# A change to a kernel

A Trainium2 kernel in raw Bass. Each change is traced through the code before it is run; then its result is given, and at the end why.

## The inputs

From the reference program:

~~~python
D_MODEL = 1024
BATCH = 1
SEQ = 256
DEPTH = 2
DEC_BATCH = 8
DEC_SEQ = 8
PAST_LEN = 2048
PAGE_SIZE = 128
ROPE_THETA = 500000.0
RMS_EPS = 1e-6
Q_BLOCK = 128
D_FF = 2816
H_A = 8
DH_A = 64
W_A = H_A * DH_A
LORA_W = 32
LORA_A = 32
LORA_G = 96
GN_EPS = 64e-5
A_COLS = 3 * W_A + LORA_W + LORA_A + LORA_G
H_B = 8
DH_B = 64
W_B = H_B * DH_B
DILATED_GROUPS = ((128, 1), (512, 4), (2048, 16))
N_GROUPS_B = len(DILATED_GROUPS)
WIN_MAX = max(w for w, _ in DILATED_GROUPS)
ROT_B = DH_B // 4
B_COLS = (N_GROUPS_B + 2) * W_B
H_C = 8
DNOPE = 64
DROPE = 32
DV = 64
Q_LORA = 384
KV_LORA = 256
W_C = H_C * DV
C_COLS = Q_LORA + KV_LORA + DROPE
N_BRANCH = 3
GATE_COLS = N_BRANCH * D_MODEL
IN_COLS = A_COLS + B_COLS + C_COLS + GATE_COLS
kernel_name = 'hybrid_rwkv7_dilated_mla_decode_step'
~~~

The reference program's inputs, by name, type and shape:

~~~text
x_prompt: float32 [1, 256, 1024]
x_sample: float32 [8, 8, 1024]
cache_mla_ckv: float32 [2, 160, 128, 256]
cache_mla_krope: float32 [2, 160, 128, 32]
cache_swa_k: float32 [2, 8, 2048, 8, 64]
cache_swa_v: float32 [2, 8, 2048, 8, 64]
state_rwkv_wkv: float32 [2, 8, 8, 64, 64]
state_rwkv_shift: float32 [2, 8, 1696]
page_table: int32 [8, 16]
w_in: float32 [2, 1024, 8000]
b_gate: float32 [2, 3072]
w_branch_a: float32 [2, 512, 1024]
w_branch_b: float32 [2, 512, 1024]
w_branch_c: float32 [2, 512, 1024]
w_out: float32 [2, 1024, 1024]
a_mu: float32 [2, 1696]
a_w0: float32 [2, 512]
a_w2: float32 [2, 32, 512]
a_a0: float32 [2, 512]
a_a2: float32 [2, 32, 512]
a_g2: float32 [2, 96, 512]
a_kk: float32 [2, 512]
a_ka: float32 [2, 512]
a_rk: float32 [2, 8, 64]
a_ln_w: float32 [2, 512]
a_ln_b: float32 [2, 512]
c_q_norm: float32 [2, 384]
c_q_up: float32 [2, 384, 768]
c_kv_norm: float32 [2, 256]
c_kv_up: float32 [2, 256, 1024]
f1_wg: float32 [2, 1024, 2816]
f1_wu: float32 [2, 1024, 2816]
f1_wd: float32 [2, 2816, 1024]
f2_wg: float32 [2, 1024, 2816]
f2_wu: float32 [2, 1024, 2816]
f2_wd: float32 [2, 2816, 1024]
n_f1_pre: float32 [2, 1024]
n_f1_post: float32 [2, 1024]
n_mix_pre: float32 [2, 1024]
n_mix_post: float32 [2, 1024]
n_f2_pre: float32 [2, 1024]
n_f2_post: float32 [2, 1024]
~~~

## The kernel

This version passes the check below. Parts that the changes do not touch are left out, as marked.

~~~python
from contextlib import ExitStack
import numpy as np
import concourse.bass as bass
from concourse import mybir
F32 = mybir.dt.float32
I32 = mybir.dt.int32
ALU = mybir.AluOpType
ACT = mybir.ActivationFunctionType
AX = mybir.AxisListType.X
P = 128
D_MODEL, DEPTH, D_FF = 1024, 2, 2816
SEQ, NB, TS, PAST, PAGE, N_POOL = 256, 8, 8, 2048, 128, 160
NS = NB * TS
T = SEQ + NS
KD, KF = D_MODEL // P, D_FF // P
H, DH = 8, 64
W_A = H * DH
A_COLS, B_COLS, C_COLS = 3 * W_A + 160, 5 * W_A, 672
Q_LORA, KV_LORA, DROPE, DNOPE = 384, 256, 32, 64
# ... lines 20 to 28 left out
SW_PARTS = (4, 4, 2)
# ... lines 30 to 49 left out
def constants():
    c = np.zeros((P, NCONST), np.float32)
    def put(name, a):
        at, w = CONST[name]
# ... lines 54 to 71 left out
    both = lambda a: np.concatenate([a, a]) * 1.0
# ... lines 73 to 106 left out
    for g, (w, d) in enumerate(GROUPS_B):
        ok = (jq >= n) & ((jq - n) % d == 0)
        m[:, SW_OWN + g * TS:SW_OWN + (g + 1) * TS] = np.where(ok, 0.0, NEG)
# ... lines 110 to 128 left out
    for i in range(40):
        depth = KD if i // 8 % 2 == 0 else 4
        if step < depth:
            return i, step, depth
        step -= depth
    return 40, 0, KD
# ... lines 135 to 140 stand in the diff
DEAL_AT["heads"] = DEAL_AT["units"] + 6 * DEAL_UNIT + DEAL_ROPE
DEAL_AT["ml"] = DEAL_AT["heads"] + 8 * DEAL_HEAD + 2
def complete(steps, kind):
    return sum(tile_of(i)[0] == kind for i in range(dealt(min(steps, N_DEAL))[0]))
SWK, SWV = SW_TILES * W_A, SW_TILES * W_A
def weight_units(io):
# ... lines 147 to 160 left out
    for n, br in enumerate("abc"):
        for u in (2 * n, 2 * n + 1):
            out.append((("pg", u), [cols(io["w_in"], KD, CG + 512 * u, CG + 512 * u + 512)]))
        out.append((("br", br), [cols(io["w_branch_" + br], 4, 0, D_MODEL)]))
# ... lines 165 to 169 left out
    slot, last, before, turn = [], {}, [], 0
# ... lines 171 to 177 left out
        elif name[0] in ("br", "wo"):
# ... lines 179 to 197 left out
def build(nc, io):
    SCB, SCC = DH ** -0.5, (DNOPE + DROPE) ** -0.5
    with ExitStack() as ctx:
# ... lines 201 to 213 left out
        gc = cut_(ys, 0, KD, T)
        ya, yb, yc = [v.rearrange("p (k t) -> p k t", k=4) for v in (ya, yb, yc_flat)]
        lora = sb("lora", 2 * W_A)
        sml = sb("sml", 16)
# ... lines 218 to 223 left out
        ps = ctx.enter_context(nc.psum_tensor("ps", [P, 8, 512], F32))
# ... lines 225 to 229 left out
        def cut(buf, at, a, b, rows=P):
# ... lines 231 to 258 left out
        PBc = cut(reg, 0, 3, C_COLS)
# ... lines 260 to 279 left out
        kvup = [reg[:, 6624:6624 + 1024], lora[:, :]]
# ... lines 281 to 284 left out
        ckvT = cut(reg, 16448, 3, T)
        rt2 = big[:, 2560:2560 + 512]
        olT = reg[:, 7648:7648 + 1024].rearrange("p (c h t) -> p c h t", c=2, h=H)
        QRz = reg[:, 2016:2016 + 2048].rearrange("p (i b n) -> p i b n", i=4, b=NB)
        PnL = ring[0:NS, 11928:11928 + NS]
        PTl = ring[0:NS, 11992:11992 + NS]
        Pown = ring[0:NS, 12056:12056 + TS]
        kr_at = [(big, 3072, big, 5120, big, 7168), (ring, 0, ring, 2048, ring, 4096), (reg, 8672, reg, 10720, reg, 12768), (reg, 13280, ring, 9088, ring, 11136)]
        KRc = [[cut(b0, at0, 8, KV_LORA), cut(b1, at1, 8, KV_LORA)] for b0, at0, b1, at1, _, _ in kr_at]
        KRr = [buf[:, at:at + 512] for _, _, _, _, buf, at in kr_at]
        QL = reg[:, 15328:15328 + 1024].rearrange("p (c b n) -> p c b n", c=2, b=NB)
        KTl = [buf[:, at:at + 2048].rearrange("p (s c k) -> p s c k", s=2, c=2) for buf, at in ((big, 0), (ring, 4608))]
        KRT = [ring[:, 6656 + 512 * i:7168 + 512 * i] for i in range(2)]
        Pl = big[:, 2048:2048 + 1024]
# ... lines 299 to 306 left out
        s_kr = [sem(f"pages_in_{i}") for i in range(4)]
# ... lines 308 to 310 left out
        S = {n: sem(n) for n in STEPS}
        per_layer = [s_dve, s_par, s_sml, s_out, s_state, s_wkv, s_shin, s_shout] + s_vw + s_kw + s_slot + list(S.values())
        units = weight_units(io)
        slot_of, before = weight_slots(units)
        uidx = {name: i for i, (name, _) in enumerate(units)}
        def landed(name):
            i = uidx[name]
            return s_slot[slot_of[i]], 16 * sum(len(units[j][1]) for j in range(i + 1) if slot_of[j] == slot_of[i])
# ... lines 319 to 325 left out
        def wslot(name, k, n, at=0):
            o = slot_of[uidx[name]] * SLOT + at
            return ring[:, o:o + k * n].rearrange("p (k n) -> p k n", k=k)
        def latent_out(e):
            return (S["lt_dve"], e // 2 + 1) if e % 2 else (S["lt_act"], e // 2 + 1)
        def evicted(n, e):
            b, a = n // 2, n % 2
            i = e - 9 * b - 4 * a - 1
            return KRT[b % 2] if i < 0 else KTl[n % 2][:, i % 2, i // 2, :]
# ... lines 335 to 348 left out
        def window(cache, l, b, part):
            src = lay(cache, l)[:, b].rearrange("a (p r) n -> p (a r) n", r=16)
# ... lines 351 to 361 left out
        def values(sp, l, b):
            if b >= 2:
                sp.wait_ge(S["sw_pv"], b - 1)
            for i, n in enumerate(SW_PARTS):
                dst = Vw[b % 2][:, 4 * i:4 * i + n, :]
                if i == 2:
                    dst = ring[:, 5120 * (b % 2) + 4096:5120 * (b % 2) + 5120]
                sp.dma_start(dst, window(io["cache_swa_v"], l, b, i)).then_inc(s_vw[b % 2], 16)
# ... lines 370 to 383 left out
        def attention_rest(sp, l):
# ... lines 385 to 388 left out
            def query_up(i):
                src = lay(io["c_q_up"], l)[:, i // 2 * P:i // 2 * P + P, i % 2 * 384:i % 2 * 384 + 384]
# ... lines 391 to 459 left out
        def _(pool):
            with pool.Fori(0, DEPTH) as l:
# ... lines 462 to 464 left out
                for b in range(NB):
                    for n in ("k", "v"):
# ... lines 467 to 470 left out
                        src = lay(io["cache_swa_" + n], l)[:, b, TS:PAST].rearrange("a r n -> (a r n)")
# ... lines 472 to 475 left out
                for b in range(NB):
# ... lines 477 to 485 left out
                    src = io["cache_mla_krope"].rearrange("l n (s r) c -> (l n s) (r c)", s=8)
                    pool.indirect_dma_start(out=KRr[b % 4], out_offset=None, in_=src, in_offset=rows_of(0)).then_inc(s_kr[b % 4], 16)
                    src = io["cache_mla_ckv"].rearrange("l n (s r) c -> (l n s) (r c)", s=16)
# ... lines 489 to 493 left out
        def _(pe):
            pe.wait_ge(s_once, ONCE)
            def mm(out, lhsT, rhs, first=True, last=True):
                return pe.matmul(out, lhsT, rhs, start=first, stop=last, skip_group_check=True)
            def tr(out, in_, rows=P):
                return pe.transpose(out, in_, ident[0:rows, 0:rows])
# ... lines 500 to 565 left out
                        u = ("br", "ab"[tile // 8])
# ... lines 567 to 727 left out
            def outputs(g):
                t, bank, i = chunk(g), 5 if g == 4 else 4, g % 2
# ... lines 730 to 774 left out
            def prompt(base, scores, rows, count, cap):
                def values(n):
                    hd, r0 = n % H, 64 * (n % 2)
                    pe.wait_ge(S["prompt_pt"], base + n + 1)
                    if n >= 2:
                        pe.wait_ge(S["prompt_y"], base + n - 1)
                    for i in range(n // H + 1):
                        q = mm(ps[r0:r0 + 64, 5, P * (n % 2):P * (n % 2) + P], rows[:, i, hd * 64:hd * 64 + 64], PTp[n % 2][:, i, :], i == 0, i == n // H)
                    q.then_inc(S["prompt_o"], 1)
# ... lines 784 to 797 left out
            def sw_prompt():
                pe.wait_ge(S["qk_ev"], 16)
                pe.wait_ge(S["roots"], ROOTS["y"])
                def scores(n):
                    t, hd = n // H, n % H
                    r0 = 64 * (hd % 2)
                    if n >= 2:
                        pe.wait_ge(S["prompt_s"], n - 1)
                    for g in range(3):
                        col = (n % 2) * 1024 + g * 256
                        o = ps[:, col // 512, col % 512:col % 512 + (t + 1) * P]
                        q = mm(o, qT[r0:r0 + 64, 4 * g + hd // 2, t * P:t * P + P], kT[r0:r0 + 64, hd // 2, 0:(t + 1) * P])
                    q.then_inc(S["prompt_mm"], 1)
                prompt(0, scores, PBv, DEAL_SW, DEAL_AT["lat"])
            def sw_sample():
# ... lines 813 to 818 left out
                q.then_inc(S["ckvT"], 1)
                def transposes(n):
                    b, part = n // 3, n % 3
                    pe.wait_ge(s_kw[part], 16 * (b + 1))
                    for c in range(4):
                        if c >= 2:
                            pe.wait_ge(S["kt_act"], 3 * n + c - 1)
                        elif n:
                            pe.wait_ge(S["kt_act" if c == 0 else "kt_dve"], 3 * n if c == 0 else n)
                        for t in range(SW_PARTS[part]):
                            q = tr(ps[:, 4 + c % 2, t * P:t * P + P], Kw[:, 4 * part + t, c * P:c * P + P])
                        q.then_inc(S["kt_T"], 1)
                def scores(n):
                    b, part = n // 3, n % 3
                    if n == 0:
                        pe.wait_ge(S["ckvT_ev"], 1)
                    if part == 0 and b:
                        pe.wait_ge(S["sw_masked"], b)
                    pe.wait_ge(S["kt_act"], 3 * n + 3)
                    pe.wait_ge(S["kt_dve"], n + 1)
                    kt, nt = KTw[n % 2], SW_PARTS[part]
                    tail = lambda c, a: kt[:, c, 0:nt * P].rearrange("p (t k) -> p t k", t=nt)[:, :, a:P]
                    o = lambda c, bank, at, w: ps[32 * c:32 * c + 2 * TS, bank, at:at + w]
                    if part < 2:
                        for c in range(4):
                            mm(o(c, part, 0, 512), Qbd[:, b, 2, c, :], kt[:, c, :])
                        for c in range(4):
                            mm(o(c, 2, P * part, P), Qbd[:, b, 1, c, :], tail(c, 96))
                        for c in range(4):
                            q = mm(o(c, 3, 32 * part, 32), Qbd[:, b, 0, c, :], tail(c, 120))
                    else:
                        for c in range(4):
                            mm(o(c, 2, 2 * P, 2 * P), Qbd[:, b, 1, c, :], kt[:, c, 0:2 * P])
                        for c in range(4):
                            mm(o(c, 3, 64, 64), Qbd[:, b, 0, c, :], tail(c, 96))
                        for g in range(3):
                            for c in range(4):
                                q = mm(o(c, 3, P + g * TS, TS), Qbd[:, b, g, c, :], kT[:, c, SEQ + TS * b:SEQ + TS * b + TS])
                    q.then_inc(S["sw_mm"], 1)
                def shares(b, r):
                    if r == 0:
                        pe.wait_ge(S["sw_p"], b + 1)
                        if b:
                            pe.wait_ge(S["sw_pt"], 3 * b)
                    elif r == 1:
                        if b:
                            pe.wait_ge(S["sws_done"], b)
                    else:
                        pe.wait_ge(S["sw_pt"], 3 * b + 1)
                    for t in range(4 * r, min(4 * r + 4, SW_TILES)):
                        at = t * P if t < 8 else SW_G1 + 2 * P + (t - 8) * P
                        q = tr(ps[:, 6 + r % 2, (t % 4) * P:(t % 4) * P + P], Sw[b % 2][:, at:at + P])
                    if r == 2:
                        q = tr(ps[0:NS, 6, 2 * P:3 * P], PnF)
                    q.then_inc(S["sw_PT"], 1)
                def values(b):
                    pe.wait_ge(S["sw_pt"], 3 * b + 3)
                    pe.wait_ge(s_vw[b % 2], 48 * (b // 2 + 1))
                    o = lambda c: ps[32 * c:32 * c + 2 * TS, 7, 0:P]
                    for t in range(SW_TILES):
                        for c in range(4):
                            mm(o(c), PTw[:, t, 32 * c:32 * c + 2 * TS], Vw[b % 2][:, t, c * P:c * P + P], t == 0, False)
                    for c in range(4):
                        q = mm(o(c), PTn[:, 32 * c:32 * c + 2 * TS], PBv[0:NS, 2, c * P:c * P + P], False, True)
                    q.then_inc(S["sw_pv"], 1)
                def by_channel(b):
                    pe.wait_ge(S["sw_own"], b + 1)
                    tr(ps[:, 7, P:2 * P], Ow).then_inc(S["sw_y"], 1)
                transposes(0)
                for n in range(3 * NB + 6):
                    b, part = n // 3, n % 3
# ... lines 890 to 902 left out
            def latent_prep():
# ... lines 904 to 937 left out
                for hd in range(H):
                    for c in range(2):
                        q = tr(ps[:, 1 + hd // 2, (hd % 2) * 256 + c * P:(hd % 2) * 256 + c * P + P], kvup[c][:, hd * P:hd * P + P])
# ... lines 941 to 943 left out
                for hd in range(H):
                    if hd >= 2:
                        pe.wait_ge(S["qcT_ev"], hd - 1)
                    for i, t0, rows in TOK_TILES:
                        q = tr(ps[0:96, (5, 0)[hd % 2], t0:t0 + rows], qrow[0:rows, i, hd * 96:hd * 96 + 96], rows)
# ... lines 949 to 952 left out
                for hd in range(H):
                    for c in range(2):
                        q = mm(ps[:, 1 + c, NS * hd:NS * hd + NS], kvT[:, hd, c * P:c * P + P], qcT[0:64, hd, SEQ:T])
                q.then_inc(S["ql"], 1)
                deal(2)
            def ml_prompt():
                pe.wait_ge(S["kv_ev"], 3)
                pe.wait_ge(S["prep_ev"], 2)
                pe.wait_ge(S["ql_ev"], 1)
                def scores(n):
                    t, hd = n // H, n % H
                    if n >= 2:
                        pe.wait_ge(S["prompt_s"], 2 * H + n - 1)
# ... lines 966 to 971 stand in the diff
                pe.wait_ge(S["gate"], 24)
                pe.wait_ge(S["br_ev"], 2 * KD)
# ... lines 974 to 1020 stand in the diff
                        pe.wait_ge(S["ml_p"], b + 1)
                    if b or r:
                        pe.wait_ge(S["ml_pt"], 2 * b + r)
                    for u in range(4):
                        q = tr(ps[:, 6, u * P:u * P + P], Pl[:, (4 * r + u) * P:(4 * r + u) * P + P])
                    if r:
# ... lines 1027 to 1072 stand in the diff
                    u = ("wo", m // 4)
                    pe.wait_ge(*landed(u))
                    if m >= 4:
                        pe.wait_ge(S["down_y"], DOWN0["mix"] + m - 3)
                    w = wslot(u, KD, 512)
                    for k in range(KD):
# ... lines 1079 to 1099 left out
        def _(act):
            act.wait_ge(s_once, ONCE)
            def root(tag, v, src, eps=None):
                act.activation(v, src, ACT.Ln, **({} if eps is None else {"bias": C("eps")[:, eps:eps + 1]})).then_inc(S["logs"], 1)
                act.wait_ge(S["logs"], ROOTS[tag])
                act.activation(v, v, ACT.Exp, scale=-0.5).then_inc(S["roots"], 1)
# ... lines 1106 to 1110 left out
            def square_x(tag, f=None):
                if not f:
                    logs_table()
                for k in range(KD):
                    if f:
                        act.wait_ge(S["x_" + f], k + 1)
                    act.activation(sqb[:, k, :], x[:, k, :], ACT.Square, scale=D_MODEL ** -0.5).then_inc(S["squared"], 1)
                norm(tag)
            def down(f, half, twice=False):
                logs_table()
                for m in range(KD):
                    act.wait_ge(S["down_d"], DOWN0[f] + m + 1)
                    act.activation(yt[:, m, :], ps[:, m % 4, 0:T], ACT.Copy, scale=pp(f + "_post", m))
                    act.activation(h[:, m, :], ps[:, m % 4, 0:T], ACT.Square, scale=D_MODEL ** -0.5 / half).then_inc(S["down_y"], 1)
# ... lines 1125 to 1132 left out
            def rwkv():
# ... lines 1134 to 1145 left out
                for m in range(4):
                    act.wait_ge(S["lora_wa"], m + 1)
                    act.activation(S_[0][:, m, :], ps[:, 2 * m % 6, 0:T], ACT.Sigmoid, bias=pp("a_w0", m))
                    act.activation(S_[1][:, m, :], ps[:, (2 * m + 1) % 6, 0:T], ACT.Sigmoid, bias=pp("a_a0", m)).then_inc(S["a_ready"], 1)
# ... lines 1150 to 1157 left out
                act.activation(S_[7], S_[3], ACT.Exp, scale=-1.0).then_inc(S["exps"], 1)
# ... lines 1159 to 1203 left out
            def latent_roots():
                act.wait_ge(S["latent_ms"], 6)
                act.activation(sml[:, 8:14], sml[:, 8:14], ACT.Ln).then_inc(S["latent_root"], 1)
                act.wait_ge(S["latent_root"], 1)
                act.activation(sml[:, 8:14], sml[:, 8:14], ACT.Exp, scale=-0.5).then_inc(S["latent_root"], 1)
            def bc_proj():
                rows_out(21)
                for c in range(16):
                    if c == 8:
                        act.wait_ge(S["y_centred"], 1)
                        act.activation(y_sq, S_[8], ACT.Square, scale=DH ** -0.5).then_inc(S["y_sq"], 1)
# ... lines 1215 to 1220 left out
            def gates_out(upto):
                for n in range(gates_done[0], upto):
                    gates_done[0] = n + 1
                    bank = 6 + (n % 8 + 16 * (n // 8)) % 2
                    dst = (mt, gb, gc)[n // 8][:, n % 8, :]
                    act.wait_ge(S["pgm"], n + 1)
                    act.activation(dst, ps[:, bank, 0:T], ACT.Tanh, scale=0.5, bias=pp("b_gate", n)).then_inc(S["gate"], 1)
            def sw_prompt():
                for n in range(16):
                    act.wait_ge(S["prompt_nm"], n + 1)
                    scores = Sp[n % 2][:, :, 0:(n // H + 1) * P]
                    act.activation(scores, scores, ACT.Exp, scale=SCB, bias=sml[:, 2 + n % 2:3 + n % 2], accum_out=sml[:, 4 + n % 2:5 + n % 2]).then_inc(S["prompt_e"], 1)
# ... lines 1233 to 1235 left out
            def sw_sample():
# ... lines 1237 to 1243 left out
                act.wait_ge(S["ckvT"], 1)
                act.activation(ckvT[:, 0:2, :], ps[:, 0:2, 0:T], ACT.Copy)
                act.activation(ckvT[0:96, 2, :], ps[0:96, 2, 0:T], ACT.Copy).then_inc(S["ckvT_ev"], 1)
                act.wait_ge(s_out, N_ROWS_OUT)
                keys_out(0)
                for n in range(3 * NB + 1):
                    if n + 1 < 3 * NB:
                        keys_out(n + 1)
                    if n % 3 == 0 and n:
                        b = n // 3 - 1
                        act.wait_ge(S["sw_nm"], b + 1)
                        act.activation(Sw[b % 2], Sw[b % 2], ACT.Exp, scale=SCB, bias=sml[:, 2:3], accum_out=sml[:, 4:5]).then_inc(S["sw_e"], 1)
            def latent_prep():
# ... lines 1257 to 1261 left out
                for i, bank in enumerate((5, 0)):
                    act.wait_ge(S["kv_mm"], i + 2)
                    act.activation(vrow[:, i, :], ps[:, bank, :], ACT.Copy).then_inc(S["kv_ev"], 1)
# ... lines 1265 to 1272 left out
                for hd in range(H):
                    act.wait_ge(S["qcT"], hd + 1)
                    act.activation(qcT[0:96, hd, :], ps[0:96, (5, 0)[hd % 2], 0:T], ACT.Copy).then_inc(S["qcT_ev"], 1)
                    gates_out(complete(DEAL_AT["heads"] + DEAL_HEAD * hd, "gate"))
                act.wait_ge(S["ql"], 1)
                for c in range(2):
                    q = act.activation(QL[:, c, :, :].rearrange("p b (h j) -> p h b j", h=H), ps[:, 1 + c, :].rearrange("p (h b j) -> p h b j", h=H, b=NB), ACT.Copy)
                q.then_inc(S["ql_ev"], 1)
            def ml_prompt():
                for n in range(16):
                    act.wait_ge(S["prompt_nm"], 2 * H + n + 1)
                    scores = Sp[n % 2][:, 0, 0:(n // H + 1) * P]
                    act.activation(scores, scores, ACT.Exp, scale=SCC, bias=sml[:, 2 + n % 2:3 + n % 2], accum_out=sml[:, 4 + n % 2:5 + n % 2]).then_inc(S["prompt_e"], 1)
# ... lines 1286 to 1292 stand in the diff
                        act.wait_ge(S["ml_mm"], n - 1)
# ... lines 1294 to 1314 stand in the diff
                square_x("f1_pre")
                ffn("f1")
                square_x("mix_pre", "f1")
                rwkv()
                bc_proj()
# ... lines 1320 to 1329 left out
        def _(dve):
# ... lines 1331 to 1349 left out
            def post(tag, f):
# ... lines 1351 to 1356 left out
                done = scaled(0)
                for j in range(KD // 2):
                    mine = done
                    if j + 1 < KD // 2:
                        done = scaled(j + 1)
# ... lines 1362 to 1463 left out
            pair = lambda bank: ps[:, bank, :].rearrange("p (m x c) -> p m x c", m=4, x=2)
            def masks(g):
                dve.wait_ge(S["xp"], g + 1)
                dve.tensor_tensor(XA[:, 0, :, 0], quarter(1, 256), mask("m8p", CHUNK, 4), ALU.mult)
                dve.tensor_tensor(XA[:, 0, :, 1], pair(2)[:, :, 0], mask("m8Tp", CHUNK, 4), ALU.mult).then_inc(S["masked"], 1)
# ... lines 1469 to 1558 left out
            def latent_squares(i):
# ... lines 1560 to 1563 left out
                for j, (c0, w) in enumerate(parts):
                    part, ms = PBc[0:rows, i, c0:c0 + w], sml[0:rows, 8 + 2 * i + j:9 + 2 * i + j]
# ... lines 1566 to 1592 left out
            def prompt_attention(tag, y, one_group):
                base = PROMPT0[tag]
                w = lambda n: (n // H + 1) * P
                src = lambda n: (ps[:, n % 2, 0:w(n)] if one_group else
                                 ps[:, 2 * (n % 2):2 * (n % 2) + 2, :].rearrange("p b k -> p (b k)")[:, 0:768].rearrange("p (g k) -> p g k", g=3)[:, :, 0:w(n)])
                def finish(n):
                    r0, m, t = 64 * (n % 2), (n % H) // 2, n // H
                    dve.wait_ge(S["prompt_o"], base + n + 1)
                    dve.tensor_copy(y[r0:r0 + 64, m, t * P:t * P + P], ps[r0:r0 + 64, 5, P * (n % 2):P * (n % 2) + P]).then_inc(S["prompt_y"], 1)
                    dve.wait_ge(S["prompt_y"], base + n + 1)
                for i in range(19):
                    if i < 16:
                        t = i // H
                        dve.wait_ge(S["prompt_mm"], base + i + 1)
                        scores = Sp[i % 2][:, 0, 0:w(i)] if one_group else Sp[i % 2][:, :, 0:w(i)]
# ... lines 1608 to 1637 left out
            def branch_out(n, gate, product):
                m = n % KD
                dve.wait_ge(S["brm"], n + 1)
                dve.wait_ge(S["gate"], n + 1)
                if n < KD:
                    dve.scalar_tensor_tensor(out=mt[:, m, :], in0=gate[:, m, :], scalar=1.0, in1=product, op0=ALU.add, op1=ALU.mult).then_inc(S["br_ev"], 1)
                else:
                    link(dve.scalar_tensor_tensor(out=gate[:, m, :], in0=gate[:, m, :], scalar=1.0, in1=product, op0=ALU.add, op1=ALU.mult))
                    dve.tensor_tensor(mt[:, m, :], gate[:, m, :], mt[:, m, :], ALU.add).then_inc(S["br_ev"], 1)
                dve.wait_ge(S["br_ev"], n + 1)
            def sw_sample():
# ... lines 1649 to 1663 left out
                def masked(b):
                    Sb = Sw[b % 2]
                    dve.wait_ge(S["sw_mm"], 3 * b + 3)
                    dve.tensor_tensor_reduce(Sb, ps[:, 0:4, :].rearrange("p b k -> p (b k)")[:, 0:SW_COLS], C("sws"), 1.0, NEG,
                                             ALU.add, ALU.max, sml[:, 0:1]).then_inc(S["sw_masked"], 1)
                    dve.wait_ge(S["sw_masked"], b + 1)
                    dve.tensor_scalar(sml[:, 2:3], sml[:, 0:1], -SCB, None, ALU.mult).then_inc(S["sw_nm"], 1)
                    dve.wait_ge(S["sw_nm"], b + 1)
                def groups(b):
                    Sb = Sw[b % 2]
                    part = lambda at, t, w: Sb[:, at:at + t * w].rearrange("p (t k) -> p t k", t=t)
# ... lines 1675 to 1686 left out
                def shares_out(b, r):
                    dve.wait_ge(S["sw_PT"], 3 * b + r + 1)
                    n = 4 if r < 2 else 2
                    if r == 2:
                        dve.tensor_copy(PTn, ps[0:NS, 6, 2 * P:3 * P])
                    dve.tensor_copy(PTw[:, 4 * r:4 * r + n, :], ps[:, 6 + r % 2, 0:n * P].rearrange("p (t n) -> p t n", t=n)).then_inc(S["sw_pt"], 1)
                    dve.wait_ge(S["sw_pt"], 3 * b + r + 1)
                def divided(b):
                    dve.wait_ge(S["sw_pv"], b + 1)
                    dve.tensor_scalar(Ow, ps[:, 7, 0:P], sml[:, 6 + b % 2:7 + b % 2], None, ALU.mult).then_inc(S["sw_own"], 1)
                    dve.wait_ge(S["sw_own"], b + 1)
                def result(b):
                    dve.wait_ge(S["sw_y"], b + 1)
                    for r in range(2):
                        src = ps[64 * r:64 * r + 64, 7, P:2 * P].rearrange("p (c x) -> p c x", c=4)[:, :, TS * r:TS * r + TS]
                        q = dve.tensor_copy(yb[64 * r:64 * r + 64, :, tokens(b)], src)
                    q.then_inc(S["sws_done"], 1)
                    dve.wait_ge(S["sws_done"], b + 1)
                dve.wait_ge(s_out, N_ROWS_OUT)
                keys_out(0)
                for n in range(3 * NB + 6):
                    b, part = n // 3, n % 3
# ... lines 1709 to 1720 left out
                    if part == 2 and 1 <= b <= NB:
                        shares_out(b - 1, 0)
                        shares_out(b - 1, 1)
            def latent_prep():
# ... lines 1725 to 1730 left out
                dve.tensor_copy(kfull[64:96, :, :], ckvT[64:96, 2, 0:SEQ].unsqueeze(1).to_broadcast([32, H, SEQ])).then_inc(S["prep_ev"], 1)
# ... lines 1732 to 1740 left out
                link(dve.memset(QRz, 0.0))
                for i in range(4):
                    q = dve.tensor_copy(QRz[32 * i:32 * i + 32, i].rearrange("p b (h j) -> p b h j", h=H),
                                        qcT[64:96, :, SEQ:T].rearrange("p h (b j) -> p b h j", b=NB))
                link(q)
# ... lines 1746 to 1759 stand in the diff
                    dve.wait_ge(S["ml_own"], b + 1)
                def maximum(b):
                    dve.wait_ge(S["ml_mm"], 2 * b + 2)
                    dve.tensor_reduce(sml[0:NS, 2:3], Pown, AX, ALU.max)
                    link(dve.tensor_reduce(sml[:, 0:1], ps[:, 2 * (b % 2):2 * (b % 2) + 2, :], mybir.AxisListType.XY, ALU.max))
                    link(dve.tensor_copy(sml[0:NS, 1:2], sml[NS:P, 0:1]))
                    link(dve.tensor_reduce(sml[0:NS, 3:4], sml[0:NS, 0:3], AX, ALU.max))
                    dve.tensor_scalar(sml[0:NS, 4:5], sml[0:NS, 3:4], -SCC, None, ALU.mult)
                    dve.tensor_scalar(sml[NS:P, 4:5], sml[0:NS, 3:4], -SCC, None, ALU.mult).then_inc(S["ml_nm"], 1)
                    dve.wait_ge(S["ml_nm"], b + 1)
                def own_share(b):
                    dve.wait_ge(S["ml_exp"], b + 1)
                    if b:
                        dve.memset(PnL[:, TS * (b - 1):TS * b], 0.0)
                    dve.tensor_copy(PnL[:, TS * b:TS * b + TS], Pown).then_inc(S["ml_p"], 1)
                    dve.wait_ge(S["ml_p"], b + 1)
                def divisor(b):
                    link(dve.tensor_copy(sml[0:NS, 9:10], sml[NS:P, 8:9]))
                    link(dve.tensor_reduce(sml[0:NS, 11:12], sml[0:NS, 8:11], AX, ALU.add))
                    link(dve.reciprocal(sml[0:NS, 12:13], sml[0:NS, 11:12]))
                    link(dve.tensor_copy(sml[NS:P, 12:13], sml[0:NS, 12:13]))
                    dve.tensor_scalar(Div[b % 2], C("ist"), sml[:, 12:13], None, ALU.mult).then_inc(S["ml_div"], 1)
                    dve.wait_ge(S["ml_div"], b + 1)
                def shares_out(b, r):
                    dve.wait_ge(S["ml_PT"], 2 * b + r + 1)
                    if r:
                        dve.tensor_copy(PTl, ps[0:NS, 7, 448:512])
                    dve.tensor_copy(PTL[:, 4 * r:4 * r + 4, :], ps[:, 6, :].rearrange("p (t n) -> p t n", t=4)).then_inc(S["ml_pt"], 1)
                    dve.wait_ge(S["ml_pt"], 2 * b + r + 1)
                def result(b):
# ... lines 1790 to 1817 stand in the diff
                dve.tensor_copy(pidx[:, :], pidf[:, :]).then_inc(S["pages_ready"], 1)
                dve.wait_ge(S["pages_ready"], 1)
                dve.tensor_scalar(pidf[:, 0:NB], pidf[:, 0:NB], float(8 * N_POOL), None, ALU.add)
                link(dve.tensor_scalar(pidf[:, NB:], pidf[:, NB:], float(16 * N_POOL), None, ALU.add))
                ffn("f1")
# ... lines 1823 to 1826 left out
                prompt_attention("mlp", yc, True)
# ... lines 1828 to 1834 left out
_OUT = {"yT": (P, KD, T), "o_ckv_p": (DEPTH, 1, SEQ, KV_LORA), "o_ckv_s": (DEPTH, NB, TS, KV_LORA),
        "o_krope_p": (DEPTH, 1, SEQ, DROPE), "o_krope_s": (DEPTH, NB, TS, DROPE),
# ... lines 1837 to 1839 left out
def kernel(**inputs):
# ... lines 1841 to 1843 left out
    def by_channel(v, tiles):
        out = np.zeros((v.shape[0], P, len(tiles)) + v.shape[2:], v.dtype)
        for m, (c0, rows) in enumerate(tiles):
            out[:, :rows, m] = v[:, c0:c0 + rows]
        return out
# ... lines 1849 to 1867 left out
    io = {n: nc.dram_tensor(f"in_{n}_dram", arrays[n].shape, mybir.dt.from_np(arrays[n].dtype), kind="ExternalInput").ap()
          for n in _IN}
    for n, shape in _OUT.items():
        io[n] = nc.dram_tensor(f"out_{n}_dram", shape, F32, kind="ExternalOutput").ap()
# ... lines 1872 to 1884 left out
~~~

## The check

Each version is built for the chip and then run in the instruction-level simulator with its race detector on. The run must end, and the outputs must be finite and agree with the reference within bounds. A version can fail by a data race, a semaphore race, a deadlock, NaN or inf, wrong values, a read of memory that it has not written, or a refusal by the build. The simulator fills memory that was never written with NaN and refuses most reads of bytes that still belong to an earlier tile.

## Change 1, to the kernel above

~~~diff
--- before.py
+++ after.py
@@ -135,6 +135,7 @@
 def tile_of(i):
     part = i // 8
     return ("gate" if part % 2 == 0 else "branch"), 8 * (part // 2) + i % 8
+TAIL_BANK = (4, 5, 0, 1, 2, 3, 7, 6)
 N_DEAL = 2 * (64 + 32) + 64
 DEAL_AT = {"sw": DEAL_QK, "lat": 96}
 DEAL_AT["units"] = DEAL_AT["lat"] + DEAL_LAT
@@ -966,6 +967,19 @@
                     w = (t + 1) * P
                     mm(ps[:, n % 2, 0:w], qcT[0:96, hd, t * P:t * P + P], kfull[0:96, hd, 0:w]).then_inc(S["prompt_mm"], 1)
                 prompt(2 * H, scores, vrow, DEAL_ML, N_DEAL)
+            def prompt_branch(m):
+                if m == 0:
+                    pe.wait_ge(*landed(("br", "c")))
+                if TAIL_BANK[m] == 4:
+                    pe.wait_ge(S["lt_act"], 9 * NB // 2)
+                    pe.wait_ge(S["lt_dve"], 9 * NB // 2)
+                if TAIL_BANK[m] == 7:
+                    pe.wait_ge(S["ml_olT"], NB)
+                if TAIL_BANK[m] < 4:
+                    pe.wait_ge(S["ml_exp"], NB)
+                w = wslot(("br", "c"), 4, D_MODEL)
+                for k in range(4):
+                    mm(ps[:, TAIL_BANK[m], 0:SEQ], w[:, k, m * P:m * P + P], yc[:, k, 0:SEQ], k == 0, k == 3)
             def ml_sample():
                 pe.wait_ge(S["prompt_y"], 2 * H + 16)
                 pe.wait_ge(S["ml_prep"], 1)
@@ -974,47 +988,49 @@
                 def emptied(e):
                     if e >= 0:
                         pe.wait_ge(*latent_out(e))
-                def transposes(n):
+                def transposed(n, g):
                     b, a = n // 2, n % 2
-                    pe.wait_ge(s_kr[b % 4], l * (48 * NB // 4) + 48 * (b // 4 + 1))
-                    e = 9 * b + 5 * a
-                    if a == 0:
-                        emptied(e - 2)
-                        for g in range(4):
-                            q = tr(ps[:, 4 + e % 2, g * P:g * P + P], KRr[b % 4][:, g * P:g * P + P])
-                        q.then_inc(S["lt_T"], 1)
-                        e += 1
-                    for c in range(2):
+                    if b >= NB or g >= 5 - a:
+                        return
+                    if g == 0:
+                        pe.wait_ge(s_kr[b % 4], l * (48 * NB // 4) + 48 * (b // 4 + 1))
+                    e = 9 * b + 5 * a + g
+                    emptied(e - 2)
+                    i = g - 1 + a
+                    for t in range(4):
+                        src = KRr[b % 4][:, t * P:t * P + P] if i < 0 else KRc[b % 4][i % 2][:, 4 * a + t, i // 2 * P:i // 2 * P + P]
+                        q = tr(ps[:, 4 + e % 2, t * P:t * P + P], src)
+                    q.then_inc(S["lt_T"], 1)
+                def scores(n, c):
+                    b, a = n // 2, n % 2
+                    if b >= NB:
+                        return
+                    if c == 0:
+                        if a == 0 and b >= 2:
+                            pe.wait_ge(S["ml_exp"], b - 1)
+                        done = 9 * b + 5 + 4 * a
+                        pe.wait_ge(S["lt_act"], (done + 1) // 2)
+                        pe.wait_ge(S["lt_dve"], done // 2)
+                    bank = 2 * (b % 2) + a
+                    o = lambda r, at, w: ps[64 * r:64 * r + NS, bank, at:at + w]
+                    if c < 2:
                         for r in range(2):
-                            emptied(e - 2)
-                            for t in range(4):
-                                q = tr(ps[:, 4 + e % 2, t * P:t * P + P], KRc[b % 4][r][:, 4 * a + t, c * P:c * P + P])
-                            q.then_inc(S["lt_T"], 1)
-                            e += 1
-                def scores(n):
-                    b, a = n // 2, n % 2
-                    if a == 0 and b >= 2:
-                        pe.wait_ge(S["ml_exp"], b - 1)
-                    done = 9 * b + 5 + 4 * a
-                    pe.wait_ge(S["lt_act"], (done + 1) // 2)
-                    pe.wait_ge(S["lt_dve"], done // 2)
-                    bank, kt = 2 * (b % 2) + a, KTl[n % 2]
-                    o = lambda r, at, w: ps[64 * r:64 * r + NS, bank, at:at + w]
-                    for c in range(2):
-                        for r in range(2):
-                            mm(o(r, 0, 512), QL[:, c, b, :], kt[:, r, c, :], c == 0, False)
+                            mm(o(r, 0, 512), QL[:, c, b, :], KTl[n % 2][:, r, c, :], c == 0, False)
+                        return
                     for i in range(4):
                         for r in range(2):
                             q = mm(o(r, i * P, P), QRz[:, i, b, :], KRT[b % 2][:, (2 * r + a) * P:(2 * r + a) * P + P], False, i == 3)
                     q.then_inc(S["ml_mm"], 1)
-                    if a == 1:
-                        if b >= 2:
-                            pe.wait_ge(S["ml_olT"], b - 1)
-                        o = ps[0:NS, 7, 256:256 + TS]
-                        tk = slice(SEQ + TS * b, SEQ + TS * b + TS)
-                        for c in range(2):
-                            mm(o, QL[:, c, b, :], ckvT[:, c, tk], c == 0, False)
-                        mm(o, QRz[64:96, 2, b, :], ckvT[64:96, 2, tk], False, True).then_inc(S["ml_s"], 1)
+                def own_tokens(b):
+                    if b >= NB:
+                        return
+                    if b >= 2:
+                        pe.wait_ge(S["ml_osb"], b - 1)
+                    o = ps[0:NS, 7, 256:256 + TS]
+                    tk = slice(SEQ + TS * b, SEQ + TS * b + TS)
+                    for c in range(2):
+                        mm(o, QL[:, c, b, :], ckvT[:, c, tk], c == 0, False)
+                    mm(o, QRz[64:96, 2, b, :], ckvT[64:96, 2, tk], False, True).then_inc(S["ml_s"], 1)
                 def shares(b, r):
                     if r == 0:
                         pe.wait_ge(S["ml_exp"], b + 1)
@@ -1027,46 +1043,82 @@
                         pe.wait_ge(S["ml_own"], min(b + 2, NB))
                         q = tr(ps[0:NS, 7, 448:512], PnL, NS)
                     q.then_inc(S["ml_PT"], 1)
-                def values(b):
-                    pe.wait_ge(S["ml_pt"], 2 * b + 2)
+                def values(b, part):
+                    if not 0 <= b < NB:
+                        return
+                    if part == 0:
+                        pe.wait_ge(S["ml_pt"], 2 * b + 2)
+                        pe.wait_ge(S["ml_own"], min(b + 2, NB))
+                        if b:
+                            pe.wait_ge(S["ml_olT"], b)
                     o = lambda r: ps[64 * r:64 * r + NS, 7, 0:KV_LORA]
-                    for u in range(8):
+                    for u in range(4 * part, 4 * part + 4):
                         for r in range(2):
                             mm(o(r), PTL[:, u, 64 * r:64 * r + NS], KRc[b % 4][r][:, u, :], u == 0, r == 1 and u == 7)
-                    mm(o(0), PTl, PBc[0:NS, 2, Q_LORA:Q_LORA + KV_LORA], False, True).then_inc(S["ml_pv"], 1)
+                    if part:
+                        mm(o(0), PTl, PBc[0:NS, 2, Q_LORA:Q_LORA + KV_LORA], False, True).then_inc(S["ml_pv"], 1)
                 def by_channel(b):
+                    if not 0 <= b < NB:
+                        return
                     pe.wait_ge(S["ml_osb"], b + 1)
                     pe.wait_ge(S["ml_div"], b + 1)
+                    pe.wait_ge(S["ml_pt"], min(2 * b + 4, 2 * NB))
                     for c in range(2):
                         q = mm(ps[:, 7, 320 + c * NS:320 + c * NS + NS], Osb[:, c * P:c * P + P], Div[b % 2])
                     q.then_inc(S["ml_oT"], 1)
-                transposes(0)
-                for n in range(2 * NB + 3):
-                    b, a = n // 2, n % 2
-                    if n + 1 < 2 * NB:
-                        transposes(n + 1)
-                    if a == 0 and b >= 2:
-                        by_channel(b - 2)
-                    if n < 2 * NB:
-                        scores(n)
-                    if 1 <= b <= NB:
-                        shares(b - 1, a)
-                        if a:
-                            values(b - 1)
+                for g in range(5):
+                    transposed(0, g)
+                for b in range(NB + 1):
+                    n = 2 * b
+                    transposed(n + 1, 0)
+                    scores(n, 0)
+                    transposed(n + 1, 1)
+                    scores(n, 1)
+                    transposed(n + 1, 2)
+                    scores(n, 2)
+                    values(b - 2, 0)
+                    transposed(n + 1, 3)
+                    values(b - 2, 1)
+                    if b == NB:
+                        prompt_branch(0)
+                    n = 2 * b + 1
+                    transposed(n + 1, 0)
+                    own_tokens(b)
+                    scores(n, 0)
+                    transposed(n + 1, 1)
+                    scores(n, 1)
+                    transposed(n + 1, 2)
+                    if b:
+                        shares(b - 1, 0)
+                    if b == NB:
+                        prompt_branch(1)
+                    transposed(n + 1, 3)
+                    scores(n, 2)
+                    if b:
+                        shares(b - 1, 1)
+                    transposed(n + 1, 4)
+                    by_channel(b - 2)
+                prompt_branch(2)
+                values(NB - 1, 0)
+                values(NB - 1, 1)
+                prompt_branch(3)
+                by_channel(NB - 1)
+                prompt_branch(4)
                 pe.wait_ge(S["ml_olT"], NB)
                 for hd in range(H):
                     r0 = 64 * (hd % 2)
                     for c in range(2):
-                        q = mm(ps[r0:r0 + 64, 0, (hd // 2) * NS:(hd // 2) * NS + NS], kvup[c][:, hd * P + 64:hd * P + P], olT[:, c, hd, :], c == 0, c == 1)
+                        q = mm(ps[r0:r0 + 64, 6, (hd // 2) * NS:(hd // 2) * NS + NS], kvup[c][:, hd * P + 64:hd * P + P], olT[:, c, hd, :], c == 0, c == 1)
                 q.then_inc(S["ml_yc"], 1)
+                prompt_branch(5)
+                prompt_branch(6)
             def mix():
                 pe.wait_ge(S["ml_done"], 1)
-                u = ("br", "c")
-                pe.wait_ge(*landed(u))
-                w = wslot(u, 4, D_MODEL)
+                prompt_branch(7)
+                w = wslot(("br", "c"), 4, D_MODEL)
                 for m in range(KD):
                     for k in range(4):
-                        q = mm(ps[:, m, 0:T], w[:, k, m * P:m * P + P], yc[:, k, :], k == 0, k == 3)
+                        q = mm(ps[:, TAIL_BANK[m], SEQ:T], w[:, k, m * P:m * P + P], yc[:, k, SEQ:T], k == 0, k == 3)
                     q.then_inc(S["brm"], 1)
                 pe.wait_ge(S["br_ev"], 24)
                 for m in range(KD):
@@ -1286,7 +1338,7 @@
                     gates_out(complete(DEAL_AT["ml"] + DEAL_ML * n, "gate"))
                 gates_out(24)
             def ml_sample():
-                def pages_out(n):
+                def pages_out(n, between=None):
                     b, a = n // 2, n % 2
                     first = 9 * b + 5 * a
                     if n >= 2:
@@ -1294,21 +1346,29 @@
                     for e in range(first + first % 2, first + 5 - a, 2):
                         act.wait_ge(S["lt_T"], e + 1)
                         act.activation(evicted(n, e), ps[:, 4, :], ACT.Copy).then_inc(S["lt_act"], 1)
+                        if between:
+                            between()
+                            between = None
+                    if between:
+                        between()
+                def exponentials(b):
+                    act.wait_ge(S["ml_nm"], b + 1)
+                    if b:
+                        act.wait_ge(S["ml_PT"], 2 * b)
+                    pair = ps[:, 2 * (b % 2):2 * (b % 2) + 2, :]
+                    act.activation(Pl.rearrange("p (a k) -> p a k", a=2), pair, ACT.Exp, scale=SCC, bias=sml[:, 4:5], accum_out=sml[:, 8:9])
+                    act.activation(Pown, Pown, ACT.Exp, scale=SCC, bias=sml[0:NS, 4:5], accum_out=sml[0:NS, 10:11]).then_inc(S["ml_exp"], 1)
                 pages_out(0)
-                for n in range(2 * NB + 3):
-                    b, a = n // 2, n % 2
-                    if a == 0 and b >= 2:
+                for b in range(NB + 2):
+                    if b < NB:
+                        pages_out(2 * b + 1, (lambda: exponentials(b - 1)) if b else None)
+                    elif b == NB:
+                        exponentials(NB - 1)
+                    if b >= 2:
                         act.wait_ge(S["ml_pv"], b - 1)
                         act.activation(Osb, ps[:, 7, 0:KV_LORA], ACT.Copy).then_inc(S["ml_osb"], 1)
-                    if n + 1 < 2 * NB:
-                        pages_out(n + 1)
-                    if a == 0 and 1 <= b <= NB:
-                        act.wait_ge(S["ml_nm"], b)
-                        if b >= 2:
-                            act.wait_ge(S["ml_PT"], 2 * b - 2)
-                        pair = ps[:, 2 * ((b - 1) % 2):2 * ((b - 1) % 2) + 2, :]
-                        act.activation(Pl.rearrange("p (a k) -> p a k", a=2), pair, ACT.Exp, scale=SCC, bias=sml[:, 4:5], accum_out=sml[:, 8:9])
-                        act.activation(Pown, Pown, ACT.Exp, scale=SCC, bias=sml[0:NS, 4:5], accum_out=sml[0:NS, 10:11]).then_inc(S["ml_exp"], 1)
+                    if b + 1 < NB:
+                        pages_out(2 * b + 2)
             def mix():
                 down("mix", 1.0, True)
             with act.Fori(0, DEPTH) as l:
@@ -1746,14 +1806,15 @@
                 dve.memset(PnL, 0.0).then_inc(S["ml_prep"], 1)
                 dve.wait_ge(S["ml_prep"], 1)
             def ml_sample():
-                def pages_out(n):
+                def page_out(n, g):
                     b, a = n // 2, n % 2
-                    first = 9 * b + 5 * a
+                    e = 9 * b + 5 * a + g
+                    if b >= NB or g >= 5 - a or e % 2 == 0:
+                        return
                     if n >= 2:
                         dve.wait_ge(S["ml_mm"], n - 1)
-                    for e in range(first + 1 - first % 2, first + 5 - a, 2):
-                        dve.wait_ge(S["lt_T"], e + 1)
-                        dve.tensor_copy(evicted(n, e), ps[:, 5, :]).then_inc(S["lt_dve"], 1)
+                    dve.wait_ge(S["lt_T"], e + 1)
+                    dve.tensor_copy(evicted(n, e), ps[:, 5, :]).then_inc(S["lt_dve"], 1)
                 def own_scores(b):
                     dve.wait_ge(S["ml_s"], b + 1)
                     dve.tensor_tensor(Pown, ps[0:NS, 7, 256:256 + TS], C("mls", NS), ALU.add).then_inc(S["ml_own"], 1)
@@ -1790,28 +1851,38 @@
                     dve.wait_ge(S["ml_oT"], b + 1)
                     dve.tensor_copy(olT[:, :, :, TS * b:TS * b + TS], ps[:, 7, 320:320 + 2 * NS].rearrange("p (c h j) -> p c h j", c=2, h=H)).then_inc(S["ml_olT"], 1)
                     dve.wait_ge(S["ml_olT"], b + 1)
-                pages_out(0)
-                for n in range(2 * NB + 3):
-                    b, a = n // 2, n % 2
-                    if a == 0 and 1 <= b <= NB:
+                for g in range(5):
+                    page_out(0, g)
+                for b in range(NB + 1):
+                    if b:
                         maximum(b - 1)
-                    if n + 1 < 2 * NB:
-                        pages_out(n + 1)
-                    if a == 0 and b >= 2:
-                        result(b - 2)
-                    if a == 0 and 1 <= b <= NB:
+                    if b >= 3:
+                        result(b - 3)
+                    for g in range(4):
+                        page_out(2 * b + 1, g)
+                    if b:
                         own_share(b - 1)
+                    if b < NB:
+                        own_scores(b)
+                    page_out(2 * b + 2, 0)
+                    if b:
                         divisor(b - 1)
-                    if a == 1 and b < NB:
-                        own_scores(b)
-                    if 1 <= b <= NB:
-                        shares_out(b - 1, a)
+                    for g in range(1, 3):
+                        page_out(2 * b + 2, g)
+                    if b:
+                        shares_out(b - 1, 0)
+                    page_out(2 * b + 2, 3)
+                    if b:
+                        shares_out(b - 1, 1)
+                    page_out(2 * b + 2, 4)
+                for b in (NB - 2, NB - 1):
+                    result(b)
                 dve.wait_ge(S["ml_yc"], 1)
-                dve.tensor_copy(yc[:, :, SEQ:T], ps[:, 0, 0:4 * NS].rearrange("p (m t) -> p m t", m=4)).then_inc(S["ml_done"], 1)
+                dve.tensor_copy(yc[:, :, SEQ:T], ps[:, 6, 0:4 * NS].rearrange("p (m t) -> p m t", m=4)).then_inc(S["ml_done"], 1)
                 dve.wait_ge(S["ml_done"], 1)
             def mix():
                 for n in range(2 * KD, 3 * KD):
-                    branch_out(n, gc, ps[:, n % KD, 0:T])
+                    branch_out(n, gc, ps[:, TAIL_BANK[n % KD], 0:T])
                 post("mix_post", "mix")
             with dve.Fori(0, DEPTH) as l:
                 dve.wait_ge(s_par, 16 * 5)
~~~

### Trace

1. The diff, hunk by hunk.
 - Adds `TAIL_BANK = (4, 5, 0, 1, 2, 3, 7, 6)`.
 - PE: adds `prompt_branch(m)`, which writes `ps[:, TAIL_BANK[m], 0:SEQ]` from `yc` and the slot of `("br","c")`.
 - PE: `transposes` becomes `transposed(n, g)` (banks 4/5, `lt_T`); `scores(n, c)` is split (banks 0-3, `ml_mm`); `own_tokens` is separated (bank 7, `ml_s`).
 - PE: `values(b, part)` and `by_channel` (bank 7) get new guards, and the loop is re-ordered. The head product moves to bank 6; in `mix` the loop that raises `brm` writes only columns SEQ:T.
 - ACT: `exponentials` goes between page copies; `Osb` is copied after it.
 - DVE: `page_out(n, g)` goes per piece; `result` moves to iteration b+3; `yc` is read from bank 6.

2. Page pieces. For n=0, e is 0..4; for n=1, 5..8; for n=2, 9..13. `i = g - 1 + a` matches `evicted`'s `e - 9*b - 4*a - 1`. ACT takes even e: 0,2,4; then 6,8; then 10,12. DVE takes 1,3; 5,7; 9,11,13. `scores(0,0)` waits for `lt_act` 3 and `lt_dve` 2, exactly the five pieces. Overwriting `KTl[0]` with n=2 waits for `ml_mm` 1. Last, n=15 ends at e=71, 36 pieces to each engine, which agrees with `9 * NB // 2`. The counts agree.

3. Can the re-ordered queues deadlock? Middle trip b=4.
 - PE: `values(2,0)` waits for `ml_pt` 6, `ml_own` 4 and `ml_olT` 2. DVE gives the first two in its trip 3, and `result(1)` in trip 4 after `maximum(3)`, which needs `ml_mm` 8 from PE trip 3.
 - `result(1)` needs `ml_oT` 2, from `by_channel(1)` at the end of PE trip 3.
 - `own_tokens(4)` waits for `ml_osb` 3. ACT reaches it after `pages_out(9, ...)`, whose pieces up to e=44 PE has already issued, and `exponentials(3)`, whose `ml_nm` 4 comes from `maximum(3)`.
 - `shares(3,0)` waits for `ml_exp` 4 and `ml_p` 4; DVE has the pieces 41 and 43 it needs before `own_share(3)`.
 No cycle among the printed waits.

4. SBUF reuse. `Pl`: `exponentials(b)` waits for `ml_PT` 2b, both transposes of the previous sequence. `Osb`: the new copy waits for `ml_pv`, which PE issues after the preceding `by_channel`. `Div[b % 2]`: `divisor(3)` follows `result(1)`, which waited for the product that read the old half. `PTL`: `shares_out(b-1, 0)` waits for a transpose behind `values(b-2)` on PE. `sml[:, 4:5]` is rewritten by `maximum` only after `own_share` waited for `ml_exp`. These hold.

5. Bank 7 is shared by `own_tokens` (256:264), `values` (0:256), the `PnL` transpose (448:512), `by_channel` (320:448), the ACT read into `Osb`, and three DVE reads. The Trainium skill's PSUM page says that two engines on one bank and 32-partition quadrant collide even at different columns, so disjoint columns are no protection. Each PE write needs a wait on every outstanding reader.

6. First trips. `own_tokens(1)` has no `ml_osb` wait. Is `own_scores(0)`'s read finished? `transposed(3,1)` is e=15 and waits for piece 13, `lt_dve` 7; DVE copies piece 13 after `own_scores(0)`, which itself waits for `ml_own` 1. Closed. `values(0,0)` at b=2 waits for `ml_own` 2 and `ml_pt` 2. Closed.

7. Middle trip b=4, the `PnL` transpose in `shares(3,1)`. Is ACT's `act.activation(Osb, ps[:, 7, 0:KV_LORA], ACT.Copy)` for sequence 2 finished? `values(2,1)` raises `ml_pv` to 3; `own_tokens(4)` then does `pe.wait_ge(S["ml_osb"], b - 1)`, value 3, before the transpose. Ordered by that one wait.

8. Last trip, b=8. `values(6,0)` and `values(6,1)` run, and `ml_pv` becomes 7. ACT at b=8 runs `exponentials(7)`, then waits for `ml_pv` 7 and copies bank 7 into `Osb`, raising `ml_osb` to 7. On PE, `own_tokens(8)` meets `if b >= NB: return`, so its `ml_osb` wait does not run. What else stands between `values(6,1)` and `q = tr(ps[0:NS, 7, 448:512], PnL, NS)` in `shares(7,1)`?
 - `prompt_branch(0)`: the weight wait, `lt_act` 36 and `lt_dve` 36, all page copies.
 - `shares(7,0)`: `ml_exp` 8, `ml_p` 8, `ml_pt` 14.
 - `prompt_branch(1)`, bank 5: nothing.
 - `shares(7,1)`: `ml_pt` 15 and `ml_own` 8.

9. Does any of these imply `ml_osb` 7 indirectly? `ml_exp` 8 is raised by the ACT instruction before the `Osb` copy, so it says nothing of it. `ml_p` 8 and `ml_pt` 15 come from DVE `own_share(7)`, `divisor(7)` and `shares_out(7,0)`; before them DVE waits for `ml_mm` 16, `ml_oT` 6 (`result(5)`) and `ml_PT` 15. None waits for `ml_osb` 7 or for `ml_oT` 7. The first wait for `ml_osb` 7 is in `by_channel(6)`, after the transpose. So PE's write of partitions 0-63 of bank 7 is unordered with ACT's read of all 128 partitions of it. The old order ran `by_channel(b - 2)`, with its `ml_osb` wait, before `shares(7, ...)`; the move removed the cover.

10. The tail. `values(7,0)` waits for `ml_olT` 7, `ml_pt` 16 and `ml_own` 8; `by_channel(7)` waits for `ml_osb` 8. Banks 0-3 wait for `ml_exp` 8. Bank 6 is reused after `ml_pt` 16, and `prompt_branch(7)` after `ml_done`. The SEQ:T groups start again in each bank, but the PSUM page says a start clears bits, not data, so columns 0:SEQ survive. Whether the load of `("br","c")` waits for something later than `prompt_branch(0)` stands in left-out lines.

11. Weighing: no counting or value fault appears in the printed lines. The unordered pair in trip 8 follows from the waits in every layer, though the distance in time through DVE's divisor chain makes physical overlap unlikely. A detector that goes by ordering should report a PSUM bank conflict; the forecast is a data race.

Verdict before the run: it fails with a data race (chance of passing: 22 in 100).

### Result

The version failed with a data race.

~~~text
PsumBankConflict: PSUM bank conflict (core 0): PE WRITE(ps) and the earlier Activation READ(ps) both use PSUM bank 7, partitions 0-31, and nothing orders them: the earlier instruction is Activation instruction #401 and engine PE is only synchronized with Activation instructions through #400.
Prior Instruction I-8228 : ACT Activation wait:S[ml_pv]>=7 out=[dt.float32@ring_set+8704:[[12288, 128], [1, 256]]] in=[dt.float32@ps_set+3584:[[4096, 128], [1, 256]], 0, 1, 0] func=ActivationFunctionType.Copy  update:S[ml_osb]++1
Current Instruction I-6528 :  PE Matmult wait:S[ml_own]>=8 out=[dt.float32@ps_set+4032:[[4096, 64], [1, 64]]] in=[dt.float32@cst_set:[[5244, 64], [1, 64]], dt.float32@ring_set+11928:[[12288, 64], [1, 64]]] start_tensor_calc=True stop_tensor_calc=True is_transpose=True tile_size=(64, 64) tile_position=(0, 0)  update:S[ml_PT]++1
~~~

## Trying a fix

Steps 8 and 9 found this fault. Activation #401 is the `Osb` copy after `ml_pv` 7; I-6528, waiting for `ml_own` 8, is the `PnL` transpose of `shares(7,1)`. PE is synchronized only through #400. The transpose must itself wait for `ml_osb` 7.

~~~diff
--- before.py
+++ after.py
@@ -1042,4 +1042,6 @@
                     if r:
                         pe.wait_ge(S["ml_own"], min(b + 2, NB))
+                        if b:
+                            pe.wait_ge(S["ml_osb"], b)
                         q = tr(ps[0:NS, 7, 448:512], PnL, NS)
                     q.then_inc(S["ml_PT"], 1)
~~~

In `shares(7,1)` the new wait asks for `ml_osb` 7. ACT raises it after `exponentials(7)` and `ml_pv` 7, neither of which needs this transpose, so no cycle arises. Earlier trips repeat the value that `own_tokens` already awaited. The other printed writers of bank 7 have waits for their readers. The remaining risk is the tail, not yet run: the two column groups per bank, and left-out guards on the `("br","c")` slot. Chance of passing: 83 in 100.

The patched version passed the check.

The pass confirms that the `ml_osb` wait cures the fault and that no other fault under this check lay behind it in the tail; the patched version was not run on a chip. In trip 8 the `PnL` transpose gives up any overlap with the `Osb` copy, which the bank rule forbids anyway. In earlier trips the wait repeats one already passed. Testing `ml_osb` above the return in `own_tokens` would also order the pair, but sooner than needed.

## Why change 1 failed

The Trainium skill's PSUM page decides: two engines in one bank and 32-partition quadrant collide even at different columns. Before the change, `by_channel(b - 2)` ran ahead of these shares and brought its `ml_osb` wait with it. The repair puts a true order back. On a chip an overlap raises an error and can spoil data; without that order no wait excludes one, but neither version was run there.

The trace in hindsight. Step 8 decided it, and step 9 finished it by testing `ml_exp` 8, `ml_p` 8 and `ml_pt` 15. The wait named in step 7 is not the only one in trip 4: `transposed(10, 3)` also waits for `lt_act` 24, which ACT raises after that copy; in trip 8 `transposed` returns early too. The list in step 5 leaves out later writers of bank 7, among them `prompt_branch(6)` and the SEQ:T group of `mix`; both of these come after the wait for `ml_olT` 8 and so after the readers listed there. Recounted and right: 72 page pieces, 36 to each engine; piece 13 is `lt_dve` 7; `result(5)` needs `ml_oT` 6; `shares(7,1)` waits for `ml_pt` 15.

Step 11's "makes physical overlap unlikely" is a guess that was not run. Step 10 left the load of `("br","c")` to left-out lines; the patched version's pass shows no deadlock or other fault there under this check. Steps 3 and 4, which found no cycle and no early reuse, agree with that pass.

To carry over. When a software pipeline is re-ordered, list for each PSUM bank and 32-partition quadrant the waits that order each access after the other engines' earlier accesses, reads and writes alike, and run the drain trip by hand. A helper that returns early there takes its wait with it, and disjoint columns in the bank do not replace it.
